# A change to a kernel

A Trainium2 kernel in raw Bass. Each change is traced through the code before it is run; then its result is given, and at the end why.

## The inputs

From the reference program:

~~~python
D_MODEL = 1024
BATCH = 1
SEQ = 256
DEPTH = 2
HEAD_DIM = 64
A_GROUPS = 4
A_GROUP_CH = 128
A_WIDTH = A_GROUPS * A_GROUP_CH
CHUNK = 128
DILATED_PATTERNS = ((128, 1), (512, 4), (2048, 16))
B_HEADS_PER_GROUP = 4
B_HEADS = len(DILATED_PATTERNS) * B_HEADS_PER_GROUP
B_WIDTH = B_HEADS * HEAD_DIM
B_OUT = B_HEADS_PER_GROUP * HEAD_DIM
BLOCK = 128
ROPE_THETA = 500000.0
ROPE_DIMS = HEAD_DIM // 4
C_HEADS = 8
C_WIDTH = C_HEADS * HEAD_DIM
W_LORA = 64
A_LORA = 64
V_LORA = 32
G_LORA = 128
RWKV_GN_EPS = HEAD_DIM * 1e-5
IN_SPLIT_WIDTHS = (A_WIDTH, A_WIDTH, B_WIDTH, B_WIDTH, B_WIDTH, C_WIDTH, C_WIDTH, C_WIDTH)
IN_COLS = 2 * A_WIDTH + 3 * B_WIDTH + 3 * C_WIDTH
N_BRANCHES = 3
N_GROUPS = 4
EXPERTS_PER_GROUP = 4
N_EXPERTS = N_GROUPS * EXPERTS_PER_GROUP
EXPERT_FF = 512
TOP_K_IN_GROUP = 2
RMS_EPS = 1e-6
LN_EPS = 1e-5
kernel_name = 'hybrid_gated_mixers_hier_moe'
~~~

The reference program's inputs, by name, type and shape:

~~~text
x: float32 [1, 256, 1024]
positions: int32 [1, 256]
norm_mix_g: float32 [2, 1024]
w_in: float32 [2, 1024, 4864]
gmlp_ln_g: float32 [2, 512]
gmlp_ln_b: float32 [2, 512]
gmlp_ws: float32 [2, 4, 128, 128]
gmlp_bs: float32 [2, 4, 128]
rwkv_mu_rkv: float32 [2, 3, 512]
rwkv_mu_wag: float32 [2, 3, 1024]
rwkv_w0: float32 [2, 512]
rwkv_w1: float32 [2, 1024, 64]
rwkv_w2: float32 [2, 64, 512]
rwkv_a0: float32 [2, 512]
rwkv_a1: float32 [2, 1024, 64]
rwkv_a2: float32 [2, 64, 512]
rwkv_g1: float32 [2, 1024, 128]
rwkv_g2: float32 [2, 128, 512]
rwkv_k_k: float32 [2, 512]
rwkv_k_a: float32 [2, 512]
rwkv_r_k: float32 [2, 8, 64]
rwkv_ln_w: float32 [2, 512]
rwkv_ln_b: float32 [2, 512]
rwkv_mu_v: float32 [1, 1024]
rwkv_v0: float32 [1, 512]
rwkv_v1: float32 [1, 1024, 32]
rwkv_v2: float32 [1, 32, 512]
w_branch_a: float32 [2, 512, 1024]
w_branch_b: float32 [2, 256, 1024]
w_branch_c: float32 [2, 512, 1024]
w_gate: float32 [2, 1024, 3072]
b_gate: float32 [2, 3072]
w_out: float32 [2, 1024, 1024]
norm_ffn_g: float32 [2, 1024]
router_group_w: float32 [2, 1024, 4]
router_group_b: float32 [2, 4]
router_expert_w: float32 [2, 1024, 16]
router_expert_b: float32 [2, 16]
expert_w_gate: float32 [2, 16, 1024, 512]
expert_w_up: float32 [2, 16, 1024, 512]
expert_w_down: float32 [2, 16, 512, 1024]
final_norm_g: float32 [1024]
~~~

## The kernel

This version passes the check below. Parts that the changes do not touch are left out, as marked.

~~~python
from contextlib import ExitStack
import numpy as np
import concourse.bass as bass
from concourse import mybir
F32 = mybir.dt.float32
F32R = mybir.dt.float32r
I32 = mybir.dt.int32
ACT = mybir.ActivationFunctionType
ALU = mybir.AluOpType
AX_X = mybir.AxisListType.X
P = 128
S = 256
NT = S // P
D = 1024
KC = D // P
W = 512
# ... lines 17 to 23 left out
NG = 4
EPG = 4
# ... lines 26 to 34 left out
def constants():
# ... lines 36 to 56 left out
    rows = []
# ... lines 58 to 89 left out
SEGMENTS = [(0, 0), (1, 0), (0, 1), (2, 0), (1, 1), (0, 2), (2, 1), (1, 2), (0, 3), (2, 2), (1, 3), (2, 3)]
# ... lines 91 to 115 left out
def lo_counts(q):
    return (q + 2) // 3, q - (q + 2) // 3
CHUNK_BLOCKS = (len(REST) - 3, len(REST) - 2)
# ... lines 119 to 128 stand in the diff
        landed = [0] * (2 * RING)
        pieces = lo_p = lo_v = raw = 0
        n = 0
        freed = [None] * RING
        for layer in range(LAYERS):
            rows, blocks, branches, first = [], [], [], pieces
            for kind, arg, np_ in LOADS:
# ... lines 136 to 153 left out
                rows.append(row)
            self.loads.append(rows)
# ... lines 156 to 158 left out
            self.experts.append(dict(slots=slots, landed=list(landed), pieces=pieces, lo_p=lo_p, lo_v=lo_v,
                                     first=first))
            for k in range(2 * RING):
                landed[k] += 16 * 4 * (NG + 1)
            pieces += EXPERT_PIECES * (NG + 1)
            self.piece_at += [None] * (EXPERT_PIECES * (NG + 1))
            lo_p += lo_counts(EXPERT_PIECES)[0] * (NG + 1)
            lo_v += lo_counts(EXPERT_PIECES)[1] * (NG + 1)
            freed = [[("lo_p", lo_p), ("lo_v", lo_v)]] * RING
PLAN = Plan()
# ... lines 169 to 173 left out
def hybrid_moe_kernel(nc, a):
    ctx = ExitStack()
    with ctx:
        def sb(name, shape, dt=F32):
            return ctx.enter_context(nc.sbuf_tensor(name, shape, dt))
        def sem(name):
            return ctx.enter_context(nc.semaphore(name))
        x = sb("x_res", [P, NT, D])
        hTh = sb("hTh", [P, KC, S], F32R)
        hTl = sb("hTl", [P, KC, S], F32R)
        ring = sb("ring", [P, RING, LOAD])
        wh = sb("wh", [P, HL, PIECE], F32R)
        wl = sb("wl", [P, HL, PIECE], F32R)
        proj = sb("proj", [P, NT, PCOLS])
        tab = sb("tab", [P, TABLE.shape[1]])
# ... lines 189 to 199 stand in the diff
        tmp2 = sb("tmp2", [P, W])
        tmp = [lw[:, 0, :], lw[:, 1, :], tmp2[:]]
        bc = sb("bc", [P, 6, W])
# ... lines 203 to 208 left out
        rw = sb("rw", [P, KC, 20])
# ... lines 210 to 214 left out
        PS = ctx.enter_context(nc.psum_tensor("PS", [P, 8, W], F32))
# ... lines 216 to 219 left out
        def view(at, *shape, of=arena):
            n = int(np.prod(shape))
            v = of[:, at:at + n]
            if len(shape) == 1:
                return v
            names = "abcd"[:len(shape)]
            return v.rearrange(f"p ({' '.join(names)}) -> p {' '.join(names)}",
                               **{k: s for k, s in zip(names[1:], shape[1:])})
        h_nat = view(0, NT, D)
        dhT = view(0, KC, S)
        mix = [view(2048, KC, S), view(4096, KC, S)]
        loraT = [view(6144 + 256 * m, S) for m in range(4)]
        hT = view(7168, KC, S)
        v_gate = view(2048, NT, W)
        v_old = view(0, NT, W)
        exps = [[view(4096 + 1536 * t + W * i, W) for i in range(3)] for t in range(NT)]
        SCb, SCk = view(0, CH, 2, P), view(2048, CH, 2, P)
        X, XT = view(4096, CH, P), view(5120, CH, P)
        Yl = view(6144, CH, P)
        bT, kT_c = view(6144, 4, P), view(6656, 4, P)
        Nl = [view(7168, CH, P), view(8192, CH, P)]
        qT, kT = view(0, 6, S), view(1536, 6, S)
        prob = [view(3072, 768), view(3840, 768)]
        probT = [view(4608, 6, P), view(5376, 6, P)]
        ws = view(6144, AG, P)
        wsT = view(6656, AG, P)
        yb = view(7168, NT, 256)
        vn = view(7680, W)
        yT_hi = [view(0, 4, S, of=arena_r), view(1024, 2, S, of=arena_r), view(1536, 4, S, of=arena_r)]
        yT_lo = [view(4608, 4, S, of=arena_r), view(7680, 2, S, of=arena_r), view(5632, 4, S, of=arena_r)]
        merged = view(2560, NT, D)
        gate = [proj[:, :, R0:R0 + W], proj[:, :, CK0:CK0 + W], proj[:, :, CV0:CV0 + W], aa, gg, view(6656, NT, W)]
        hT_router = view(2048, KC, S)
        hid = [view(2048, W), view(2560, W)]
# ... lines 254 to 259 stand in the diff
        def side_of(v, k, side):
            return v.rearrange("p (a b r) -> p a b r", b=2, r=2 ** k)[:, :, side, :]
        def side_of_heads(v, k, side):
            return v.rearrange("p h (a b r) -> p h a b r", b=2, r=2 ** k)[:, :, :, side, :]
        at_experts = []
        def raw_piece(ex, q):
            r = raw_slot(ring, proj, ex["slots"][q // 2 % (2 * RING)])
# ... lines 267 to 282 left out
        weight = small[:, 80:84]
        place = small[:, 84:86]
        inside = small[:, 86:96].rearrange("p (t b) -> p t b", t=NT)
# ... lines 286 to 290 left out
        bank_full = [sem(f"bank_full{b}") for b in range(8)]
        bank_read = [sem(f"bank_read{b}") for b in range(8)]
# ... lines 293 to 303 left out
        pick_ready = sem("pick_ready")
        own_ready = sem("own_ready")
# ... lines 306 to 311 stand in the diff
        hidTh_ready = sem("hidTh_ready")
        mTh_ready = sem("mTh_ready")
# ... lines 314 to 332 left out
        hnat_ready = sem("hnat_ready")
        hT_v = sem("hT_v")
        hT_a = sem("hT_a")
# ... lines 336 to 386 left out
        def _(sp):
            sp.dma_start(x[:], a["x"].rearrange("b (t p) d -> p (b t) d", p=P)).then_inc(x_in, 16)
            sp.dma_start(tab[:, 0:FIRST_COLS], a["table"][:, 0:FIRST_COLS]).then_inc(const_in, 16)
            def rows(layer):
                if layer == 0:
                    sp.wait_ge(rows_clear, 1)
                for r0, n, src in ((0, 8, a["norm_mix_g"][layer].rearrange("(r p) -> r p", p=P)),
                                   (8, 24, a["rwkv_mu_wag"][layer].rearrange("m (r p) -> (m r) p", p=P)),
                                   (32, 8, a["rwkv_mu_v"][0].rearrange("(r p) -> r p", p=P)),
                                   (40, 8, a["norm_ffn_g"][layer].rearrange("(r p) -> r p", p=P)),
                                   (48, 4, a["gmlp_bs"][layer])):
                    sp.dma_start(vec_rows[r0:r0 + n, :], src).then_inc(rows_in, 16)
                for r0, n, src in ((0, 6, a["b_gate"][layer].rearrange("(r n) -> r n", n=W)),
                                   (6, 1, a["rwkv_w0"][layer:layer + 1]),
                                   (7, 1, a["rwkv_a0"][layer:layer + 1]),
                                   (8, 1, a["rwkv_v0"][0:1])):
                    sp.dma_start(bias_rows[r0:r0 + n, :], src).then_inc(rows_in, 16)
                sp.dma_start(bias_rows[9:10, 0:4], a["router_group_b"][layer:layer + 1]).then_inc(rows_in, 16)
                sp.dma_start(bias_rows[9:10, 4:20], a["router_expert_b"][layer:layer + 1]).then_inc(rows_in, 16)
# ... lines 406 to 414 left out
            def load(layer, row):
                kind, arg, slot = row["kind"], row["arg"], row["slot"]
                for name, value in row["wait"] or ():
                    sp.wait_ge(stream[name], value)
# ... lines 419 to 443 left out
            def expert_loads(layer, i, group, first):
                ex = PLAN.experts[layer]
                n_p, n_v = lo_counts(EXPERT_PIECES)
                start = group * (EPG * D * W)
                for m in range(EXPERT_LOADS):
                    k = m % (2 * RING)
                    which, e = SEGMENTS[m // 2]
# ... lines 451 to 468 left out
                    sp.dma_start(dst, src.rearrange("(c p n) -> p c n", p=P, n=n)).then_inc(landed[ex["slots"][k]], 16)
            rows(0)
            for layer in range(LAYERS):
# ... lines 472 to 494 left out
                ex = PLAN.experts[layer]
                sp.wait_ge(lo_p, ex["lo_p"])
# ... lines 497 to 510 left out
                largest, which = counts(sp)
# ... lines 512 to 523 left out
        def _(pool):
            def lo(layer, p):
                slot, _, i = PLAN.piece_at[p]
                pool.wait_ge(hi_ready, p + 1)
                pool.tensor_tensor(wl[:, p % HL, :], ring[:, slot, i * PIECE:(i + 1) * PIECE],
                                   wh[:, p % HL, :].bitcast(F32), ALU.subtract).then_inc(lo_p, 1)
            def expert_lo(layer, i):
                ex = PLAN.experts[layer]
                for q in range(EXPERT_PIECES):
                    if q % 3 == 0:
                        k = (ex["pieces"] + q) % HL
                        pool.wait_ge(hi_ready, i * EXPERT_PIECES + (ex["pieces"] + q + 1))
                        pool.tensor_tensor(pieces_of(wl[:, k, :], q), raw_piece(ex, q),
                                           pieces_of(wh[:, k, :].bitcast(F32), q), ALU.subtract).then_inc(lo_p, 1)
            for layer in range(LAYERS):
                blocks = PLAN.blocks[layer]
# ... lines 540 to 544 left out
                for c in range(NT):
# ... lines 546 to 550 left out
                    for k in range(LEVELS):
# ... lines 552 to 556 left out
                        m = tab[:, at:at + P].unsqueeze(1).to_broadcast([P, CH, P])
                        pool.tensor_tensor(Nl[k % 2], SCb[:, :, 0, :], m, ALU.mult).then_inc(n_ready, 1)
                    for p in range(p1 + 2, p1 + 4):
# ... lines 560 to 565 stand in the diff
                largest, _ = counts(pool)
                with pool.If(largest > P):
                    expert_lo(layer, NG)
# ... lines 569 to 572 left out
        def _(pe):
            jobs, fulls = [0] * 8, [0] * 8
            raw = [0]
            def open_bank(b):
                if jobs[b]:
                    pe.wait_ge(bank_read[b], jobs[b])
            def close_bank(b, mm):
                mm.then_inc(bank_full[b], 1)
                jobs[b] += 1
                fulls[b] += 1
            def raw_load(layer, n):
                row = PLAN.loads[layer][n]
                pe.wait_ge(landed[row["slot"]], row["landed"])
                return ring[:, row["slot"], :]
            def transposes(bank, srcs):
                open_bank(bank)
                for i, s in enumerate(srcs):
                    n = s.shape[0]
                    mm = pe.transpose(PS[:, bank, i * P:i * P + n], s, ident[0:n, 0:n])
                close_bank(bank, mm)
            def norm_transposes(n, kind):
                for i, bank in enumerate((2, 4, 3, 5)):
                    if i % 2 == 0:
                        pe.wait_ge(hnat_ready, 2 * (n - 1) + i // 2 + 1)
                        if kind == "mix":
                            pe.wait_ge(hnat_a, n + i // 2)
                    transposes(bank, [h_nat[:, t, (2 * i + j) * P:(2 * i + j + 1) * P] for j in range(2)
                                      for t in range(NT)])
            def add_bias(out, row, n):
                return pe.matmul(out, selector[:, row:row + 1].to_broadcast([64, P]), bias_parts[:, 0:n],
                                 start=False, stop=True)
            def dense_piece(layer, blk, j, banks=(0, 1), bias=None, tiles=range(NT), branch=None):
# ... lines 605 to 612 left out
                ex = PLAN.experts[layer]
                pe.wait_ge(lo_p, ex["lo_p"] - (ex["pieces"] - 1 - p))
# ... lines 615 to 641 left out
            def raw_done(n=1):
                pe.drain().then_inc(raw_used, n)
            pe.wait_ge(const_in, 16)
            for layer in range(LAYERS):
# ... lines 646 to 705 left out
                for c in range(NT):
# ... lines 707 to 713 left out
                    for half in range(2):
                        for b, lhs, i in ((4, bT, 0), (5, bT, 1), (6, kT_c, 0), (7, kT_c, 1)):
                            rows = slice(64 * i, 64 * i + 64)
# ... lines 717 to 803 left out
                def attend_scores(job):
                    head, t = job // NT, job % NT
                    n = (t + 1) * P
                    for gr in range(3):
                        hh = gr * BHG + head
                        rows, q = slice(64 * (hh % 2), 64 * (hh % 2) + 64), hh // 2
# ... lines 810 to 862 left out
                for br in range(3):
                    if br:
                        dense(layer, gates[br + 3], bias=br + 3)
                    for half in range(2):
                        _, p0, p1 = PLAN.branches[layer][2 * br + half]
# ... lines 868 to 873 left out
                pe.wait_ge(bank_read[2], jobs[2])
                pe.wait_ge(bank_read[3], jobs[3])
# ... lines 876 to 878 left out
                pe.wait_ge(hT_v, 3 * layer + 3)
                pe.wait_ge(hT_a, 2 * layer + 2)
                for t in range(NT):
                    b = 6 + t
                    open_bank(b)
                    for c in range(KC):
# ... lines 885 to 888 left out
                    close_bank(b, add_bias(PS[:, b, 0:20], 9, 20))
                pe.wait_ge(g_ready, layer + 1)
                open_bank(4)
                pe.matmul(PS[:, 4, 0:4], const("low_strict"), hot[:, 0, :], start=True, stop=True)
                pe.matmul(PS[:, 4, 4:8], const("ones"), hot[:, 0, :], start=True, stop=False)
                pe.matmul(PS[:, 4, 4:8], const("low_strict"), hot[:, 1, :], start=False, stop=True)
# ... lines 895 to 904 stand in the diff
                    for t in range(NT):
                        mm = pe.matmul(PS[:, b, 0:EPG], pick01[:, t, :], own[:, t, :],
# ... lines 907 to 918 stand in the diff
                def signal(ins, s):
                    ins.then_inc(s, 1)
                    tally[s.name] = (s, tally.get(s.name, (s, 0))[1] + 1)
                def group_tile(i, more):
                    def wait_bank(b, n):
                        pe.wait_ge(bank_read[b], i * TILE_JOBS[b] + (base[b] + n))
                    def turn_hidden(e):
                        pe.wait_ge(bank_read[4], i * TILE_JOBS[4] + (base[4] + e + 1))
                        wait_bank(1, e)
                        for c in range(4):
# ... lines 929 to 953 stand in the diff
                            q = 4 * s + r
                            n_p, n_v = lo_counts(q + 1)
                            if q % 3 == 0:
                                pe.wait_ge(lo_p, i * lo_counts(EXPERT_PIECES)[0] + (ex["lo_p"] + n_p))
                            else:
                                pe.wait_ge(lo_v, i * lo_counts(EXPERT_PIECES)[1] + (ex["lo_v"] + n_v))
                            k = (ex["pieces"] + q) % HL
                            h_ = wh[:, k, :].rearrange("p (c n) -> p c n", c=2)
                            l_ = wl[:, k, :].rearrange("p (c n) -> p c n", c=2)
                            if which < 2:
                                b, n = ((0, e), (4, e))[which]
# ... lines 965 to 970 left out
                            for j in range(2):
                                if which < 2:
                                    xh, xl = xTh[:, 2 * r + j, :], xTl[:, 2 * r + j, :]
# ... lines 974 to 981 left out
                            signal(mm, piece_used)
                            if which == 0 and r == 1 and e:
                                turn_hidden(e - 1)
                    for half in range(2):
# ... lines 986 to 992 stand in the diff
                    group_tile(i, True)
                largest, _ = counts(pe)
                tally.clear()
                with pe.If(largest > P):
                    group_tile(NG, False)
# ... lines 998 to 1001 left out
                for b in range(8):
                    jobs[b] += NG * TILE_JOBS[b] + LAST_JOBS[b]
                    fulls[b] += NG * TILE_FULL[b] + LAST_FULL[b]
        @block.scalar
        def _(act):
# ... lines 1007 to 1009 left out
            def take(b):
                taken[b] += 1
                act.wait_ge(bank_full[b], taken[b])
            def give(b):
                act.sem_inc(bank_read[b], 1)
            def step(ins):
                steps[0] += 1
                ins.then_inc(a_step, 1)
                act.wait_ge(a_step, steps[0])
            def evac(b, out, func=ACT.Copy, signal=None, n=W, rows=P, scale=1.0, pat=None, piece=None):
                if piece is None:
                    take(b)
                else:
                    act.wait_ge(piece_used, piece)
                src = PS[0:rows, b, 0:n]
                step(act.activation(out, src if pat is None else src.rearrange(*pat[0], **pat[1]), func, scale=scale))
                give(b)
                if signal is not None:
                    act.sem_inc(signal, 1)
            def norm(n, kind):
# ... lines 1030 to 1050 left out
                for i, b in enumerate((2, 3)):
# ... lines 1052 to 1060 left out
                    if i:
                        act.sem_inc(hT_a, 1)
                    if kind == "mix":
# ... lines 1064 to 1067 left out
                        act.wait_ge(hT_v, 3 * layer + i + 1)
                        act.activation(hTh[:, 4 * i + 2:4 * i + 4, :], hT[:, 4 * i + 2:4 * i + 4, :], ACT.Copy)\
                            .then_inc(hTh_ready, 1)
            def hi_upto(layer, p1):
                for p in range(done[0], min(p1, PLAN.blocks[layer][-1][2])):
                    slot, value, i = PLAN.piece_at[p]
                    act.wait_ge(landed[slot], value)
# ... lines 1075 to 1087 left out
            for layer in range(LAYERS):
# ... lines 1089 to 1096 left out
                act.activation(bias_parts[0:32, :], bias_rows[:], ACT.Copy).then_inc(bias_hi, 1)
# ... lines 1098 to 1192 left out
                for dst, n in zip(yT_hi, (4, 2, 4)):
                    for q in range(n // 2):
                        b = 2 + q % 2
                        take(b)
                        act.activation(dst[:, 2 * q:2 * q + 2, :], PS[:, b, :].rearrange("p (c t) -> p c t", c=2),
                                       ACT.Copy).then_inc(yTh_ready, 1)
# ... lines 1199 to 1204 left out
                for q in range(4):
                    b = 2 + q % 2
                    take(b)
                    act.activation(hTh[:, 2 * q:2 * q + 2, :], PS[:, b, :].rearrange("p (c t) -> p c t", c=2),
# ... lines 1209 to 1225 stand in the diff
                    tally[s.name] = (s, tally.get(s.name, (s, 0))[1] + 1)
                def group_tile(i, more):
                    def full(b, n):
                        act.wait_ge(bank_full[b], i * TILE_FULL[b] + (base_full[b] + n + 1))
                    def through(q):
                        act.wait_ge(piece_used, i * EXPERT_PIECES + (PLAN.experts[layer]["pieces"] + q + 1))
                    def hi(q):
                        m = q // 2
                        k = m % (2 * RING)
                        slot = ex["slots"][k]
                        if q % 2 == 0:
                            act.wait_ge(landed[slot], i * 64 + (ex["landed"][slot] + 16 * (m // (2 * RING) + 1)))
                        act.wait_ge(piece_used, i * EXPERT_PIECES + (ex["pieces"] + q - HL + 1))
                        w = (ex["pieces"] + q) % HL
                        signal(act.activation(pieces_of(wh[:, w, :], q), raw_piece(ex, q), ACT.Copy), hi_ready)
                    def turned_hi(e):
# ... lines 1242 to 1247 stand in the diff
                        ahead = range(4 * s + 4, 4 * s + 8) if s < 11 else ()
                        for q in ahead[0:2]:
                            hi(q)
                        if which == 0 and e:
# ... lines 1252 to 1254 left out
                        if which == 0:
                            through(4 * s + 3)
                            signal(act.activation(hid[e % 2], PS[:, 0, :], ACT.Silu), bank_read[0])
# ... lines 1258 to 1268 stand in the diff
                               bank_read[2 + half])
                with act.Fori(0, NG) as i:
# ... lines 1271 to 1273 left out
                with act.If(largest > P):
                    group_tile(NG, False)
# ... lines 1276 to 1279 left out
                for b in range(8):
                    taken[b] = base_full[b] + NG * TILE_FULL[b] + LAST_FULL[b]
            norm(2 * LAYERS + 1, "final")
        @block.vector
        def _(dve):
            taken = [0] * 8
            steps = [0]
            def take(b):
                taken[b] += 1
                dve.wait_ge(bank_full[b], taken[b])
            def give(b):
                dve.sem_inc(bank_read[b], 1)
            def step(ins):
                steps[0] += 1
                ins.then_inc(v_step, 1)
                dve.wait_ge(v_step, steps[0])
# ... lines 1296 to 1308 left out
            def norm(n, kind):
# ... lines 1310 to 1319 left out
                for half in range(2):
# ... lines 1321 to 1327 left out
                    if kind != "final":
                        dve.sem_inc(hnat_ready, 1)
# ... lines 1330 to 1337 left out
                for i, b in enumerate((4, 5)):
# ... lines 1339 to 1347 left out
                    if kind == "mix":
                        dve.sem_inc(hT_v, 1)
# ... lines 1350 to 1354 left out
                if kind == "router":
                    dve.sem_inc(hT_v, 1)
# ... lines 1357 to 1375 left out
            for layer in range(LAYERS):
                norm(2 * layer + 1, "mix")
                dve.wait_ge(hT_a, 2 * layer + 1)
# ... lines 1379 to 1382 left out
                dve.tensor_tensor(bias_parts[32:64, :], bias_rows[:], bias_parts[0:32, :].bitcast(F32),
                                  ALU.subtract).then_inc(bias_lo, 1)
# ... lines 1385 to 1594 left out
                for br in range(3):
                    for half in range(2):
                        for t in range(NT):
# ... lines 1598 to 1600 left out
                            if t == NT - 1:
                                dve.wait_ge(piece_used, PLAN.branches[layer][2 * br + half][2])
# ... lines 1603 to 1610 left out
                for q in range(4):
# ... lines 1612 to 1615 left out
                    dve.sem_inc(bank_read[b], 1)
                for half, blk in enumerate(BLOCK_ORDER["out"]):
                    for t in range(NT):
                        if t == NT - 1:
                            dve.wait_ge(piece_used, PLAN.blocks[layer][blk][2])
# ... lines 1621 to 1632 left out
                ex = rt[:, 40:50].rearrange("p (t n) -> p t n", t=NT)
# ... lines 1634 to 1638 left out
                prod = rt[:, 96:128].rearrange("p (t g n) -> p t g n", t=NT, g=NG)
# ... lines 1640 to 1643 left out
                place3, over3 = place.unsqueeze(2), over.unsqueeze(2)
                plan_f = rt[:, 152:154]
                fb = const("first").unsqueeze(1).to_broadcast([P, NT, 4])
                def choose(hot_, vals, top):
                    step(dve.tensor_reduce(top, vals, AX_X, ALU.max))
                    tt(hot_, vals, top.to_broadcast([P, NT, 4]), ALU.is_equal)
                    tt(hot_, hot_, fb, ALU.mult)
                    step(dve.tensor_reduce(mx, hot_, AX_X, ALU.max))
                    tt(hot_, hot_, mx.to_broadcast([P, NT, 4]), ALU.is_equal)
                choose(one[0], lg[:, :, 0:4], mg)
                dve.sem_inc(g_ready, 1)
                tt(ex[:, :, 0:4], lg[:, :, 0:4], mg.to_broadcast([P, NT, 4]), ALU.subtract)
                take(4)
                step(dve.tensor_copy(rt[:, 132:144], PS[:, 4, 0:12]))
                give(4)
                tt(ranks, ranks, hot, ALU.mult)
                step(dve.tensor_reduce(place3, ranks, AX_X, ALU.add))
                ts(over, place, float(P), None, ALU.is_ge)
                stt(place, over, -float(P), place, ALU.mult, ALU.add)
                step(dve.tensor_copy(inside[:, :, NG:NG + 1], over3))
                ts(over, over, -1.0, 1.0, ALU.mult, ALU.add)
                tt(inside[:, :, 0:NG], hot, over3.to_broadcast([P, NT, NG]), ALU.mult)
                spot = const("place")
                def pick_tile(b):
                    for t in range(NT):
# ... lines 1669 to 1676 stand in the diff
                step(dve.tensor_reduce(plan_f[:, 1:2], big, AX_X, ALU.max))
                step(dve.tensor_copy(plan_i[:], plan_f))
                dve.sem_inc(plan_ready, 1)
                for t in range(NT):
                    tt(prod[:, t], lg[:, t, 4:20].rearrange("p (g n) -> p g n", g=NG),
                       one[0][:, t, :].unsqueeze(2).to_broadcast([P, NG, 4]), ALU.mult)
# ... lines 1683 to 1687 left out
                tt(ex[:, :, 4:5], m12[1], m12[0], ALU.subtract)
                dve.sem_inc(logit_ready, 1)
                dve.wait_ge(rexp_ready, layer + 1)
                step(dve.tensor_reduce(gpr, ex[:, :, 0:4], AX_X, ALU.add))
                ts(den2, ex[:, :, 4:5], 1.0, None, ALU.add)
                tt(gpr, gpr, den2, ALU.mult)
                step(dve.reciprocal(gpr, gpr))
                tt(one[2], one[2], ex[:, :, 4:5].to_broadcast([P, NT, 4]), ALU.mult)
                tt(one[1], one[1], one[2], ALU.add)
                tt(own, one[1], gpr.to_broadcast([P, NT, 4]), ALU.mult)
# ... lines 1698 to 1713 stand in the diff
                    tally[s.name] = (s, tally.get(s.name, (s, 0))[1] + 1)
                def group_tile(i, more):
                    def full(b, n):
                        dve.wait_ge(bank_full[b], i * TILE_FULL[b] + (base_full[b] + n + 1))
                    def through(q):
                        dve.wait_ge(piece_used, i * EXPERT_PIECES + (PLAN.experts[layer]["pieces"] + q + 1))
                    def lo(q):
# ... lines 1721 to 1724 left out
                        signal(dve.tensor_tensor(pieces_of(wl[:, w, :], q), raw_piece(exp_, q),
                                                 pieces_of(wh[:, w, :].bitcast(F32), q), ALU.subtract), lo_v)
                    def turned_lo(e):
# ... lines 1728 to 1740 stand in the diff
                            lo(q)
                        if which == 0 and e:
                            turned_lo(e - 1)
                        for q in ahead[2:3]:
                            lo(q)
                        if which == 1:
# ... lines 1747 to 1768 stand in the diff
                    group_tile(i, True)
                dve.wait_ge(bank_read[4], base[4] + NG * TILE_JOBS[4])
                dve.sem_inc(tiles_done, 1)
                largest, _ = counts(dve)
                tally.clear()
                with dve.If(largest > P):
                    group_tile(NG, False)
# ... lines 1776 to 1778 left out
                for b in range(8):
                    taken[b] = base_full[b] + NG * TILE_FULL[b] + LAST_FULL[b]
                dve.wait_ge(bank_read[4], base[4] + NG * TILE_JOBS[4] + LAST_JOBS[4])
# ... lines 1782 to 1784 left out
            for t in range(NT):
                if t:
                    dve.wait_ge(hnat_a, 2 * LAYERS + 2)
                tt(h_nat[:, t, :], h_nat[:, t, :], fg, ALU.mult)
# ... lines 1789 to 1811 left out
~~~

## The check

Each version is built for the chip and then run in the instruction-level simulator with its race detector on. The run must end, and the outputs must be finite and agree with the reference within bounds. A version can fail by a data race, a semaphore race, a deadlock, NaN or inf, wrong values, a read of memory that it has not written, or a refusal by the build. The simulator fills memory that was never written with NaN and refuses most reads of bytes that still belong to an earlier tile.

## Change 1, to the kernel above

~~~diff
--- before.py
+++ after.py
@@ -119,10 +119,10 @@
 REST_QKV = 2 * (len(REST) - 2)
 BLOCK_ORDER = {"time": range(0, 3), "rest": range(3, 3 + len(REST)), "gate": range(3 + len(REST), 9 + len(REST)),
                "out": range(9 + len(REST), 11 + len(REST))}
-TILE_FULL = {0: 0, 1: 4, 2: 0, 3: 0, 4: 1, 5: 2, 6: 2, 7: 3}
-LAST_FULL = {0: 0, 1: 4, 2: 0, 3: 0, 4: 1, 5: 1, 6: 1, 7: 2}
-TILE_JOBS = {0: 4, 1: 4, 2: 1, 3: 1, 4: 5, 5: 2, 6: 2, 7: 3}
-LAST_JOBS = {0: 4, 1: 4, 2: 1, 3: 1, 4: 5, 5: 1, 6: 1, 7: 2}
+TILE_FULL = {0: 0, 1: 4, 2: 0, 3: 0, 4: 1, 5: 1, 6: 1, 7: 3}
+LAST_FULL = {0: 0, 1: 4, 2: 0, 3: 0, 4: 1, 5: 3, 6: 3, 7: 3}
+TILE_JOBS = {0: 4, 1: 4, 2: 1, 3: 1, 4: 5, 5: 1, 6: 1, 7: 3}
+LAST_JOBS = {0: 4, 1: 4, 2: 1, 3: 1, 4: 5, 5: 3, 6: 3, 7: 3}
 class Plan:
     def __init__(self):
         self.loads, self.blocks, self.branches, self.experts, self.piece_at = [], [], [], [], []
@@ -189,11 +189,14 @@
         at_arena = (nc.sbuf_base + 31) // 32 * 32
         arena = sb("arena", [P, 9216])
         arena_r = nc.alloc_sbuf_tensor_at("arena_r", [P, 9216], F32R, offset=at_arena)
+        at_lw = (nc.sbuf_base + 31) // 32 * 32
         lw = sb("lw", [P, NT, W])
         aa = sb("aa", [P, NT, W])
         gg = sb("gg", [P, NT, W])
         kk = sb("kk", [P, NT, W])
         at_krT = (nc.sbuf_base + 31) // 32 * 32
+        assert at_krT == at_lw + 4 * 4 * NT * W
+        mix_r = nc.alloc_sbuf_tensor_at("mix_r", [P, 4 * NT * W], F32R, offset=at_lw)
         krT = sb("krT", [P, 4, 2, P])
         hidTh = nc.alloc_sbuf_tensor_at("hidTh", [P, 4, P], F32R, offset=at_krT)
         hidTl = nc.alloc_sbuf_tensor_at("hidTl", [P, 4, P], F32R, offset=at_krT + 4 * W)
@@ -254,6 +257,11 @@
         pickT = view(3072, NT, P)
         pick01 = view(3328, NT, P)
         group_sum = view(3584, NT, W)
+        h_hi = [hTh[:, 4:8, :].rearrange("p a n -> p (a n)"), hTl[:, 4:8, :].rearrange("p a n -> p (a n)")]
+        h_lo = view(0, NT, D, of=arena_r)
+        later_hi = view(4608, NG - 1, KC, P, of=arena_r)
+        pick_all = view(7680, NT, NG * P, of=arena_r)
+        later_lo = mix_r[:, 0:3 * NT * W].rearrange("p (s c n) -> p s c n", s=NG - 1, c=KC)
         xTh = hTh[:, 0:4, :].rearrange("p a (b n) -> p (a b) n", b=2)
         xTl = hTl[:, 0:4, :].rearrange("p a (b n) -> p (a b) n", b=2)
         HALF_COLS = P // 2
@@ -306,6 +314,9 @@
         x_ready = sem("x_ready")
         rn_ready = sem("rn_ready")
         hnat_a = sem("hnat_a")
+        hh_ready = sem("hh_ready")
+        hl_ready = sem("hl_ready")
+        xTl_ready = sem("xTl_ready")
         xTh_ready = sem("xTh_ready")
         g_ready = sem("g_ready")
         exps_ready = sem("exps_ready")
@@ -560,6 +571,12 @@
                         lo(layer, p)
                 for p in range(p1 + 4, blocks[-1][2]):
                     lo(layer, p)
+                pool.wait_ge(hT_a, 2 * layer + 2)
+                pool.wait_ge(hT_v, 3 * layer + 3)
+                for t in range(NT):
+                    pool.wait_ge(hh_ready, NT * layer + t + 1)
+                    pool.tensor_tensor(h_lo[:, t, :], h_nat[:, t, :], h_hi[t].bitcast(F32), ALU.subtract)\
+                        .then_inc(hl_ready, 1)
                 with pool.Fori(0, NG) as i:
                     expert_lo(layer, i)
                 pool.wait_ge(plan_ready, layer + 1)
@@ -895,10 +912,10 @@
                 pe.matmul(PS[:, 4, 8:12], const("ones"), hot[:, 0, :], start=True, stop=False)
                 close_bank(4, pe.matmul(PS[:, 4, 8:12], const("ones"), hot[:, 1, :], start=False, stop=True))
                 ex = PLAN.experts[layer]
-                def gather(b, part):
-                    for c in range(4 * part, 4 * part + 4):
+                def gather_last(b, rows):
+                    for c in range(4 * (b - 5), 4 * (b - 5) + 4):
                         for t in range(NT):
-                            mm = pe.matmul(PS[:, b, (c % 4) * P:(c % 4 + 1) * P], h_nat[:, t, c * P:(c + 1) * P],
+                            mm = pe.matmul(PS[:, b, (c % 4) * P:(c % 4 + 1) * P], rows(t)[:, c * P:(c + 1) * P],
                                            pick01[:, t, :], start=(t == 0), stop=(t == NT - 1))
                     return mm
                 def gather_weights(b):
@@ -907,12 +924,14 @@
                                        start=(t == 0), stop=(t == NT - 1))
                     return mm
                 pe.wait_ge(pick_ready, layer * (NG + 1) + 1)
-                for b in (5, 6):
-                    open_bank(b)
-                    close_bank(b, gather(b, b - 5))
-                pe.wait_ge(own_ready, layer + 1)
-                open_bank(7)
-                close_bank(7, gather_weights(7))
+                pe.wait_ge(hl_ready, NT * (layer + 1))
+                for c in range(KC):
+                    for b, rows in ((c % 4, lambda t: h_hi[t]), (4 + c % 4, lambda t: h_lo[:, t, :])):
+                        open_bank(b)
+                        for t in range(NT):
+                            mm = pe.matmul(PS[:, b, :], rows(t)[:, c * P:(c + 1) * P], pick_all[:, t, :],
+                                           start=(t == 0), stop=(t == NT - 1))
+                        close_bank(b, mm)
                 base = list(jobs)
                 at_experts.append((base, list(fulls)))
                 tally = {}
@@ -929,25 +948,26 @@
                             mm = pe.transpose(PS[:, 1, c * P:(c + 1) * P], hid[e % 2][:, c * P:(c + 1) * P], ident)
                         signal(mm, bank_full[1])
                     pe.wait_ge(pick_ready, i + (layer * (NG + 1) + 1))
+                    if not more:
+                        for n, rows in enumerate((lambda t: h_hi[t].bitcast(F32), lambda t: h_nat[:, t, :])):
+                            for b in (5, 6):
+                                wait_bank(b, n)
+                                signal(gather_last(b, rows), bank_full[b])
                     wait_bank(7, 0)
                     for t in range(NT):
                         mm = pe.transpose(PS[:, 7, t * P:(t + 1) * P], pick01[:, t, :], ident)
                     signal(mm, bank_full[7])
                     for s, (which, e) in enumerate(SEGMENTS):
                         if which == 0 and e == 0:
-                            wait_bank(5, 0)
-                            wait_bank(6, 0)
+                            x_count = i + (layer * (NG + 2) + (1 if more else 2))
+                            pe.wait_ge(xTh_ready, x_count)
+                            pe.wait_ge(xTl_ready, x_count)
+                        if which == 1 and e == 0:
+                            pe.wait_ge(own_ready, layer + 1)
+                            wait_bank(7, 1)
+                            signal(gather_weights(7), bank_full[7])
                         if s == 11:
-                            if more:
-                                pe.wait_ge(pick_ready, i + (layer * (NG + 1) + 2))
-                                wait_bank(5, 0)
-                                signal(gather(5, 0), bank_full[5])
                             turn_hidden(3)
-                            if more:
-                                wait_bank(6, 0)
-                                signal(gather(6, 1), bank_full[6])
-                                wait_bank(7, 1)
-                                signal(gather_weights(7), bank_full[7])
                         if which == 2:
                             pe.wait_ge(bank_read[1], i * TILE_JOBS[1] + (base[1] + e + 1))
                         for r in range(4):
@@ -986,7 +1006,7 @@
                         pe.wait_ge(bank_read[2 + half], i * TILE_JOBS[2] + (base[2 + half] + 1))
                     for n, b in enumerate((7, 5, 6, 4)):
                         t, half = n // 2, n % 2
-                        wait_bank(b, {7: 2, 5: 1, 6: 1, 4: 4}[b] if more else {7: 1, 5: 0, 6: 0, 4: 4}[b])
+                        wait_bank(b, {7: 2, 5: 0 if more else 2, 6: 0 if more else 2, 4: 4}[b])
                         signal(pe.matmul(PS[:, b, :], pickT[:, t, :], group_sum[:, half, :], start=True, stop=True),
                                bank_full[b])
                 with pe.Fori(0, NG) as i:
@@ -1209,17 +1229,23 @@
                                    ACT.Copy).then_inc(mTh_ready, 1)
                 hi_upto(layer, blocks[-1][2])
                 norm(2 * layer + 2, "router")
+                for t in range(NT):
+                    act.wait_ge(hnat_ready, 4 * layer + 4)
+                    act.activation(h_hi[t], h_nat[:, t, :], ACT.Copy).then_inc(hh_ready, 1)
+                ex = PLAN.experts[layer]
+                base, base_full = at_experts[layer]
+                for c in range(KC):
+                    b = c % 4
+                    take(b)
+                    act.activation(xTh[:, c, :], PS[:, b, 0:P], ACT.Copy)
+                    act.activation(later_hi[:, 0:NG - 1, c, :], PS[:, b, P:NG * P].rearrange("p (s n) -> p s n", n=P),
+                                   ACT.Copy).then_inc(bank_read[b], 1)
+                for b in (2, 3):
+                    act.wait_ge(bank_read[b], base[b])
+                act.sem_inc(xTh_ready, 1)
                 act.wait_ge(logit_ready, layer + 1)
                 step(act.activation(rt[:, 40:50], rt[:, 40:50], ACT.Exp))
                 act.sem_inc(rexp_ready, 1)
-                ex = PLAN.experts[layer]
-                base, base_full = at_experts[layer]
-                def gathered_hi(b, value):
-                    act.wait_ge(bank_full[b], value)
-                    return act.activation(xTh[:, 4 * (b - 5):4 * (b - 5) + 4, :],
-                                          PS[:, b, :].rearrange("p (c t) -> p c t", c=4), ACT.Copy)
-                for b in (5, 6):
-                    gathered_hi(b, base_full[b]).then_inc(xTh_ready, 1)
                 tally = {}
                 def signal(ins, s):
                     ins.then_inc(s, 1)
@@ -1242,6 +1268,14 @@
                         full(1, e)
                         signal(act.activation(hidTh[:], PS[:, 1, :].rearrange("p (c t) -> p c t", c=4), ACT.Copy),
                                hidTh_ready)
+                    if not more:
+                        for b in (5, 6):
+                            full(b, 0)
+                            signal(act.activation(xTh[:, 4 * (b - 5):4 * (b - 5) + 4, :],
+                                                  PS[:, b, :].rearrange("p (c t) -> p c t", c=4), ACT.Copy),
+                                   bank_read[b])
+                        act.wait_ge(bank_read[6], i * TILE_JOBS[6] + (base[6] + 1))
+                        signal(act.drain(), xTh_ready)
                     for q in range(4):
                         hi(q)
                     for s, (which, e) in enumerate(SEGMENTS):
@@ -1258,11 +1292,12 @@
                         for q in ahead[3:4]:
                             hi(q)
                         if s == 10:
-                            if more:
-                                signal(gathered_hi(5, i * TILE_FULL[5] + (base_full[5] + 1)), xTh_ready)
                             turned_hi(3)
                             if more:
-                                signal(gathered_hi(6, i * TILE_FULL[6] + (base_full[6] + 1)), xTh_ready)
+                                through(4 * s + 3)
+                                signal(act.activation(xTh.rearrange("p c n -> p (c n)"),
+                                                      later_hi[:, bass.ds(i % (NG - 1), 1), :, :].rearrange("p s c n -> p (s c n)"),
+                                                      ACT.Copy), xTh_ready)
                     for half in range(2):
                         through(EXPERT_PIECES - 2 + half)
                         signal(act.activation(group_sum[:, half, :], PS[:, 2 + half, :], ACT.Copy),
@@ -1669,8 +1704,22 @@
                         ins = dve.tensor_scalar(pick01[:, t, :], spot, place[:, t:t + 1], inside[:, t, bass.ds(b, 1)],
                                                 ALU.is_equal, ALU.mult)
                     return ins
+                for t in range(NT):
+                    step(dve.scalar_tensor_tensor(
+                        out=pick_all[:, t, :].rearrange("p (s n) -> p s n", n=P),
+                        in0=spot.unsqueeze(1).to_broadcast([P, NG, P]), scalar=place[:, t:t + 1],
+                        in1=inside[:, t, 0:NG].unsqueeze(2).to_broadcast([P, NG, P]),
+                        op0=ALU.is_equal, op1=ALU.mult))
                 step(pick_tile(0))
                 dve.sem_inc(pick_ready, 1)
+                for c in range(KC):
+                    b = 4 + c % 4
+                    take(b)
+                    dve.tensor_copy(xTl[:, c, :], PS[:, b, 0:P])
+                    step(dve.tensor_copy(later_lo[:, 0:NG - 1, c, :],
+                                         PS[:, b, P:NG * P].rearrange("p (s n) -> p s n", n=P)))
+                    give(b)
+                dve.sem_inc(xTl_ready, 1)
                 step(dve.tensor_reduce(plan_f[:, 0:1], total, AX_X, ALU.max))
                 ts(big, total, float(P), None, ALU.is_gt)
                 tt(big, big, const("index"), ALU.mult)
@@ -1698,16 +1747,6 @@
                 dve.sem_inc(own_ready, 1)
                 exp_ = PLAN.experts[layer]
                 base, base_full = at_experts[layer]
-                def gathered_lo(b, value):
-                    dve.wait_ge(xTh_ready, value)
-                    c = 4 * (b - 5)
-                    return dve.tensor_tensor(xTl[:, c:c + 4, :], PS[:, b, :].rearrange("p (c t) -> p c t", c=4),
-                                             xTh[:, c:c + 4, :].bitcast(F32), ALU.subtract)
-                x0 = layer * 2 * (NG + 1)
-                for b in (5, 6):
-                    gathered_lo(b, x0 + b - 4).then_inc(bank_read[b], 1)
-                dve.wait_ge(bank_full[7], base_full[7])
-                dve.tensor_copy(weight, PS[:, 7, 0:EPG]).then_inc(bank_read[7], 1)
                 tally = {}
                 def signal(ins, s):
                     ins.then_inc(s, 1)
@@ -1728,13 +1767,18 @@
                         dve.wait_ge(hidTh_ready, i * EPG + (layer * EPG * (NG + 1) + e + 1))
                         signal(dve.tensor_tensor(hidTl[:], PS[:, 1, :].rearrange("p (c t) -> p c t", c=4),
                                                  hidTh[:].bitcast(F32), ALU.subtract), bank_read[1])
+                    if not more:
+                        for b in (5, 6):
+                            full(b, 1)
+                            signal(dve.tensor_copy(xTl[:, 4 * (b - 5):4 * (b - 5) + 4, :],
+                                                   PS[:, b, :].rearrange("p (c t) -> p c t", c=4)), bank_read[b])
+                        dve.wait_ge(bank_read[6], i * TILE_JOBS[6] + (base[6] + 2))
+                        signal(dve.drain(), xTl_ready)
                     for q in range(4):
                         lo(q)
                     full(7, 0)
                     signal(dve.tensor_copy(pickT, PS[:, 7, 0:NT * P].rearrange("p (t n) -> p t n", t=NT)),
                            bank_read[7])
-                    if more:
-                        signal(pick_tile(i + 1), pick_ready)
                     for s, (which, e) in enumerate(SEGMENTS):
                         ahead = range(4 * s + 4, 4 * s + 8) if s < 11 else ()
                         for q in ahead[0:2]:
@@ -1747,22 +1791,24 @@
                             through(4 * s + 3)
                             dve.wait_ge(bank_read[0], i * TILE_JOBS[0] + (base[0] + e + 1))
                             if e == 0:
-                                dve.wait_ge(bank_read[7], i * TILE_JOBS[7] + base[7])
+                                full(7, 1)
+                                signal(dve.tensor_copy(weight, PS[:, 7, 0:EPG]), bank_read[7])
+                                dve.wait_ge(bank_read[7], i * TILE_JOBS[7] + (base[7] + 2))
+                                if more:
+                                    signal(pick_tile(i + 1), pick_ready)
                             signal(dve.scalar_tensor_tensor(out=hid[e % 2], in0=PS[:, 4, :], scalar=weight[:, e:e + 1],
                                                             in1=hid[e % 2], op0=ALU.mult, op1=ALU.mult), bank_read[4])
                         for q in ahead[3:4]:
                             lo(q)
                         if s == 10:
-                            if more:
-                                signal(gathered_lo(5, i * 2 + (x0 + 3)), bank_read[5])
                             turned_lo(3)
                             if more:
-                                signal(gathered_lo(6, i * 2 + (x0 + 4)), bank_read[6])
-                                full(7, 1)
-                                signal(dve.tensor_copy(weight, PS[:, 7, 0:EPG]), bank_read[7])
+                                signal(dve.tensor_copy(
+                                    xTl.rearrange("p c n -> p (c n)"),
+                                    later_lo[:, bass.ds(i % (NG - 1), 1), :, :].rearrange("p s c n -> p (s c n)")), xTl_ready)
                     for n, b in enumerate((7, 5, 6, 4)):
                         t, half = n // 2, n % 2
-                        full(b, {7: 2, 5: 1, 6: 1, 4: 0}[b] if more else {7: 1, 5: 0, 6: 0, 4: 0}[b])
+                        full(b, {7: 2, 5: 0 if more else 2, 6: 0 if more else 2, 4: 0}[b])
                         xs = x[:, t, half * W:(half + 1) * W]
                         signal(dve.tensor_tensor(xs, xs, PS[:, b, :], ALU.add), bank_read[b])
                 with dve.Fori(0, NG) as i:
~~~

### Trace

1. Hunks in order.
- Tables: banks 5, 6 go to 1 job per loop tile and 3 in the last tile. Bank 7 has 3 in both.
- `mix_r`: a new F32R alias over `lw`, `aa`, `gg`, `kk`.
- New views: `h_hi` (upper half of `hTh`, `hTl`), `h_lo` (`arena_r` 0..2048), `later_hi` (4608..7680), `pick_all` (7680..8704), `later_lo` (`mix_r` 0..3072).
- New semaphores `hh_ready`, `hl_ready`, `xTl_ready`.
- Pool: `h_lo = h_nat - h_hi`.
- PE: `gather_last`, plus an up-front gather of 8 chunks over banks 0..7. The first `gather_weights(7)` is removed.
- PE tile: the last-tile gathers, x waits, `gather_weights` moved to segment (1,0), new final bank counts.
- ACT: writes `h_hi`, evacuates banks 0..3, refills `xTh`.
- DVE: writes `pick_all`, evacuates banks 4..7, moves the `weight` copy and `pick_tile(i + 1)`, refills `xTl`.

2. Shapes. `hTh[:, 4:8, :]` is 4×256 = 1024 = D per token tile. `xTh` and `xTl` use chunks 0:4, so they are disjoint from `h_hi`. `pick_all[:, t, :]` has 512 columns, which fills one bank. `later_lo` is 3·2·512 = 3072 = 3·8·128. The assert needs four tensors of 4096 bytes, 16384 = 4·4·2·512, and it holds. `later_hi` begins at 4608, where `group_sum` (3584 + 1024) ends. No SBUF is added.

3. The Pool subtract. `h_lo = view(0, NT, D, of=arena_r)` covers the same bytes as `h_nat = view(0, NT, D)`, because `arena_r` sits at `at_arena`. The instruction is therefore in place: it writes through the name `arena_r` and reads through `arena`, with identical element positions. Does it overwrite `h_nat` while another engine still reads it?
- ACT's read is covered by `pool.wait_ge(hh_ready, NT * layer + t + 1)`, attached to the activation.
- PE's router transposes read `h_nat` into banks 2, 4, 3, 5. ACT raises `hT_a` after evacuating banks 2 and 3, and DVE raises `hT_v` for "router" after banks 4 and 5. Pool waits for `hT_a` 2 and `hT_v` 3 in layer 0, and 4 and 6 in layer 1. These are the values PE itself uses before the router matmuls, and they put the transposes before the overwrite.
All operands are SBUF, which GpSimd may use.

4. Names on those bytes. After the subtract, the up-front gather reads `h_lo` under `arena_r`, the name that wrote it, behind `hl_ready` 2 (layer 0) or 4 (layer 1). `gather_last` reads the same bytes as `h_nat` under `arena`, last written under `arena_r`. It runs only inside `If(largest > P)`. The values are the lo parts, as `xTl` needs. The passing kernel also alternates names here (`yT_hi[0]` at 0 of `arena_r`, then `h_nat`), but there each printed read follows a write under its own name. Whether the simulator refuses this cross-name read is not shown by any printed line. It matters only if a group holds more than 128 of the 256 tokens.

5. `h_hi` write by ACT into `hTh[:, 4:8]`, `hTl[:, 4:8]`. The last PE readers are the "out" dense blocks. DVE waits `piece_used` for those blocks before adding into `x`, and then raises `hnat_ready`. ACT waits `hnat_ready` 4·layer + 4, so the write follows. The router matmul operands (lines 885–888) and the router branch of `norm` are left out. `hT_router` at 2048 is outside `hTh`.

6. `pick_all` and `later_hi` cover old `hT`, `Nl`, `yT_lo` and `gate[5]`. All their readers precede the out projection, and so precede the router norm that DVE has passed. `later_lo` over `lw`, `aa`, `gg` is the same case. DVE writes it and DVE reads it, under `mix_r` both times.

7. Up-front gather, with J the earlier job count of each bank.
- c = 0..3: `open_bank` waits `bank_read[b]` ≥ J.
- c = 4..7: it waits J + 1, given by ACT's `.then_inc(bank_read[b], 1)` or DVE's `give(b)`.
- Bank 4: the ranks job is taken and given by DVE before `pick_ready`, so the `take` counts run in order.
- Inputs: `pick_ready` follows the `step` on each `pick_all` write. `h_hi` reaches PE through `hh_ready` → Pool → `hl_ready`.
ACT's router norm needs nothing from this loop, so no cycle forms. Banks 0..3 are read only by ACT and banks 4..7 only by DVE.

8. First `xTh_ready`. ACT's `sem_inc` is a sequencer instruction, so it needs a completion wait in front. `base[3]` includes both up-front jobs and is reached by the c = 7 `later_hi` activation. The Trainium skill page "PSUM — Partial Sum Buffer" gives ScalarE as strict FIFO. That increment sits on the last of the sixteen writes, so it covers the unsignalled `xTh` copies. On DVE, `step` on the second copy of each pair does the same before `give` and `xTl_ready`.

9. x counts. Per layer: 1 up front, 4 in the loop, 1 in the last tile, which gives 6 = NG + 2. Loop waits are 1, 2, 3, 4, and the last tile waits 6. Layer 1 starts at 7, which needs the skip branch to add 1. That branch (lines 998–1001, 1276–1279, 1776–1778) is left out. The `tally` collected through `signal` holds one `xTh_ready` and one `xTl_ready` for that tile.

10. Bank tallies per tile.
- Bank 7 fulls: transposes, weights, final matmul = 3. Reads: `pickT`, `weight`, add = 3. `wait_bank(7, 0/1/2)` and `full(7, 0/1/2)` agree in both kinds of tile.
- Banks 5, 6 in the loop: one matmul and one add, index 0.
- Last tile: hi gather (ACT `full(b, 0)`), lo gather behind `wait_bank(b, 1)` (DVE `full(b, 1)`), final at index 2. That is 3, matching `LAST_*`.
- ACT waits `bank_read[6]` base + 4 + 1 and DVE waits base + 4 + 2, each its own read.

11. Refill at s = 10, segment (1,3), the last reader of x.
- ACT waits `through(43)` before overwriting `xTh`.
- DVE already passed `through(4 * s + 3)` in the `which == 1` branch of the same s.
- Slot `i % 3` gives 0, 1, 2 for groups 1..3. At i = 3 it rewrites slot 0, which nothing needs.
- In the last tile ACT overwrites `xTh` after its own copy, and DVE overwrites `xTl` likewise. Both follow `bank_full[b]`, which PE raises after its whole loop, including bank reads that come later in those engines' FIFO.
- The refill writes have register-offset SBUF sources and an F32R destination; `hTh` already receives F32R writes.

12. `pick01` and `weight`.
- `pick_tile(i + 1)` now follows `full(7, 1)`, which comes after both PE readers of `pick01` in tile i (transposes and `gather_weights`).
- PE waits `pick_ready` i + 1 at the tile start. The counts are 1 + 4 = NG + 1.
- The `weight` write for tile i + 1 follows `full(7, 1)`, which comes after PE's `bank_read[4]` waits in tile i (`turn_hidden`) for the earlier readers. Its pointer read waits `bank_read[7]` + 2, its own completion.
- `own_ready` comes before DVE's loop, so PE's wait at s = 1 is met.

13. Values. The pick matrices are 0/1, and hi and lo are F32R data, so `xTh` + `xTl` reproduce the gathered rows. `spot == place` times `inside[:, t, g]` equals `pick_tile(g)`.

14. Weighing. No fault is certain on the printed lines. The riskiest new access is the in-place Pool write of `h_lo` over `h_nat`, closed by `pool.wait_ge(hT_a, ...)`, `pool.wait_ge(hT_v, ...)` and `hh_ready`. The cross-name read in `gather_last` remains possible, and only on the overflow path. The version is expected to pass.

Verdict before the run: it passes the check (chance of passing: 66 in 100).

### Result

The version passed the check.

## Why change 1 passed

A near version read memory that it had not written, or went out of bounds:

~~~text
RuntimeError: Attempt to read data for sbuf tensor mix_r_50 (id: 20) accessed memory that's potentially conflicting with
  - kk (line 178, 
~~~

From that version to this one:

~~~diff
--- before.py
+++ after.py
@@ -260,7 +260,7 @@
         h_hi = [hTh[:, 4:8, :].rearrange("p a n -> p (a n)"), hTl[:, 4:8, :].rearrange("p a n -> p (a n)")]
         h_lo = view(0, NT, D, of=arena_r)
-        later_hi = view(4608, NG, KC, P, of=arena_r)
+        later_hi = view(4608, NG - 1, KC, P, of=arena_r)
         pick_all = view(7680, NT, NG * P, of=arena_r)
-        later_lo = mix_r[:].rearrange("p (s c n) -> p s c n", s=NG, c=KC)
+        later_lo = mix_r[:, 0:3 * NT * W].rearrange("p (s c n) -> p s c n", s=NG - 1, c=KC)
         xTh = hTh[:, 0:4, :].rearrange("p a (b n) -> p (a b) n", b=2)
         xTl = hTl[:, 0:4, :].rearrange("p a (b n) -> p (a b) n", b=2)
@@ -1297,5 +1297,5 @@
                                 through(4 * s + 3)
                                 signal(act.activation(xTh.rearrange("p c n -> p (c n)"),
-                                                      later_hi[:, bass.ds(i, 1), :, :].rearrange("p s c n -> p (s c n)"),
+                                                      later_hi[:, bass.ds(i % (NG - 1), 1), :, :].rearrange("p s c n -> p (s c n)"),
                                                       ACT.Copy), xTh_ready)
                     for half in range(2):
@@ -1806,5 +1806,5 @@
                                 signal(dve.tensor_copy(
                                     xTl.rearrange("p c n -> p (c n)"),
-                                    later_lo[:, bass.ds(i, 1), :, :].rearrange("p s c n -> p (s c n)")), xTl_ready)
+                                    later_lo[:, bass.ds(i % (NG - 1), 1), :, :].rearrange("p s c n -> p (s c n)")), xTl_ready)
                     for n, b in enumerate((7, 5, 6, 4)):
                         t, half = n // 2, n % 2
~~~

The tightest spot is the refill of `xTl` at `s == 10`. It runs on every trip of `dve.Fori(0, NG)`, i = 0..3, while the up-front gather writes only `later_lo[:, 0:NG - 1, c, :]`, slots 0..2. A slot is KC·P = 1024 elements, so those slots cover `lw`, `aa` and `gg`.

The near version viewed all of `mix_r` with `s=NG` and read `bass.ds(i, 1)`. At i = 3 that is elements 3072..4096, the bytes of `kk`, which no printed line writes under `mix_r`. The message names that pair, `mix_r_50` and `kk`. The deciding rule comes from the check and the message: most reads of bytes that still belong to an earlier tensor are refused.

Here `bass.ds(i % (NG - 1), 1)` gives 0, 1, 2, 0, and the view ends at `3 * NT * W` = 3072. Every read lands on bytes that DVE wrote under `mix_r`, completed by `step` before the loop. The copy at i = 3 feeds no matmul, since the overflow tile waits for count 6 and overwrites `xTl`. Its signal still supplies one of the `NG + 2` counts of `xTl_ready` per layer. Neither version was run on the chip.

The trace in hindsight. Steps 6 and 11 decided it: `later_lo` is written and read under `mix_r`, and `i % 3` stays in written slots. Step 14 ranked the Pool write of `h_lo` as riskiest, while the near version broke at the refill index.

Step 11 is false in "it rewrites slot 0": slot 0 is read, and `xTh` and `xTl` are written.

Steps 3, 5, 6 and 9 rested on left-out lines (`norm`, earlier readers, the skip branch); the pass clears them for the path that ran. Step 4's doubt about `gather_last` reading `h_nat` stays open. The message shows a cross-name read refused; that branch was likely not run.

To carry over. When a loop reads a slot of an aliased buffer by the loop register, run the last trip and check that the slot was written under the reading name. This holds even when that trip's copy is never used.
